# A change to a kernel

A Trainium2 kernel in Tile. Each change is traced through the code before it is run; then its result is given, and at the end why.

## The inputs

From the reference program:

~~~python
D_MODEL = 2048
BATCH = 1
SEQ = 256
DEPTH = 2
N_META = 16
N_A_LAYERS = DEPTH // 2
N_B_LAYERS = DEPTH - N_A_LAYERS
D_RNN = 5 * D_MODEL // 4
N_GATE_BLOCKS = 16
GATE_BLOCK = D_RNN // N_GATE_BLOCKS
CONV_WIDTH = 4
LRU_C = 8.0
HEAD_DIM = 128
N_DIFF_HEADS = D_MODEL // (2 * HEAD_DIM)
QK_WIDTH = 2 * N_DIFF_HEADS * HEAD_DIM
V_WIDTH = N_DIFF_HEADS * 2 * HEAD_DIM
D_FF = 4 * D_MODEL
ROPE_THETA = 10000.0
Q_BLOCK = 128
NORM_EPS = 1e-6
SUBLN_EPS = 1e-5
kernel_name = "yoco_rglru_diffattn_hybrid"
_drawn_inputs = setup_inputs
def setup_inputs(seed: int = 0) -> dict:
    key = jax.random.key(seed)
    ks = jax.random.split(key, 24)
    f32 = jnp.float32
    def nrm(k, shape, fan_in):
        return jax.random.normal(k, shape, f32) * (fan_in ** -0.5)
    def gain(k, shape):
        return 1.0 + 0.05 * jax.random.normal(k, shape, f32)
    u = jax.random.uniform(ks[10], (N_A_LAYERS, D_RNN), f32, minval=0.9, maxval=0.999)
    a0 = u ** (1.0 / LRU_C)
    a_lambda = jnp.log(a0) - jnp.log1p(-a0)
    return {
        "x": jax.random.normal(ks[0], (BATCH, SEQ, D_MODEL), f32),
        "meta_tokens": jax.random.normal(ks[1], (N_META, D_MODEL), f32),
        "a_norm_g": gain(ks[2], (N_A_LAYERS, D_MODEL)),
        "a_w_in": nrm(ks[3], (N_A_LAYERS, D_MODEL, 2 * D_RNN), D_MODEL),
        "a_conv_w": nrm(ks[4], (N_A_LAYERS, CONV_WIDTH, D_RNN), CONV_WIDTH),
        "a_conv_b": 0.02 * jax.random.normal(ks[5], (N_A_LAYERS, D_RNN), f32),
        "a_w_r": nrm(ks[6], (N_A_LAYERS, N_GATE_BLOCKS, GATE_BLOCK, GATE_BLOCK), GATE_BLOCK),
        "a_b_r": 0.02 * jax.random.normal(ks[7], (N_A_LAYERS, D_RNN), f32),
        "a_w_i": nrm(ks[8], (N_A_LAYERS, N_GATE_BLOCKS, GATE_BLOCK, GATE_BLOCK), GATE_BLOCK),
        "a_b_i": 0.02 * jax.random.normal(ks[9], (N_A_LAYERS, D_RNN), f32),
        "a_lambda": a_lambda,
        "a_w_out": nrm(ks[11], (N_A_LAYERS, D_RNN, D_MODEL), D_RNN),
        "kv_norm_g": gain(ks[12], (D_MODEL,)),
        "w_kv": nrm(ks[13], (D_MODEL, QK_WIDTH + V_WIDTH), D_MODEL),
        "b_norm_g": gain(ks[14], (N_B_LAYERS, D_MODEL)),
        "b_w_q": nrm(ks[15], (N_B_LAYERS, D_MODEL, QK_WIDTH), D_MODEL),
        "b_lambda": 0.1 * jax.random.normal(ks[16], (N_B_LAYERS, 4, HEAD_DIM), f32),
        "b_subln_g": gain(ks[17], (N_B_LAYERS, 2 * HEAD_DIM)),
        "b_w_o": nrm(ks[18], (N_B_LAYERS, V_WIDTH, D_MODEL), V_WIDTH),
        "mlp_norm_g": gain(ks[19], (DEPTH, D_MODEL)),
        "mlp_w1": nrm(ks[20], (DEPTH, D_MODEL, D_FF), D_MODEL),
        "mlp_w2": nrm(ks[21], (DEPTH, D_FF, D_MODEL), D_FF),
        "final_norm_g": gain(ks[22], (D_MODEL,)),
    }
def setup_inputs(seed=0):
    import zlib
    import numpy as np
    out = dict(_drawn_inputs(seed))
    spreads = {}
    factors = {'a_b_r': 8.0, 'a_b_i': 8.0, 'kv_norm_g': 2.716, 'b_norm_g': 6.325, 'b_subln_g': 3.041}
    for name, (base, spread) in spreads.items():
        noise = np.random.default_rng([zlib.crc32(name.encode()), seed]).standard_normal(out[name].shape)
        drawn = base * np.exp(spread * noise) if base else spread * noise
        out[name] = __import__('jax').numpy.asarray(drawn.astype(out[name].dtype))
    for name, factor in factors.items():
        out[name] = (out[name] * factor).astype(out[name].dtype)
    return out
~~~

## The kernel

This version passes the check below. Parts that the changes do not touch are left out, as marked.

~~~python
import math
from contextlib import ExitStack
import numpy as np
import concourse.bass as bass
import concourse.tile as tile
from concourse import mybir
from concourse._compat import with_exitstack
from concourse.masks import make_identity
F32 = mybir.dt.float32
F32R = mybir.dt.float32r
AF = mybir.ActivationFunctionType
ALU = mybir.AluOpType
AX = mybir.AxisListType
PSUM = bass.MemoryType.PSUM
P = 128
D = 2048
SEQ = 256
NM = 16
T = NM + SEQ
KT = D // P
DR = 2560
RT = DR // P
FF = 8192
NH = 8
HD = 128
NG = 4
GW = NG * P
EPS = 1e-6
SUB_EPS = 1e-5
LAMBDA_INIT = 0.8 - 0.6 * math.exp(-0.3 * 1)
NEG = -1.0e30
FCH = 8
NF = FF // (FCH * P)
GELU_C = math.sqrt(2.0 / math.pi)
WBUFS = 3
AHEAD = 2
WARM = 9
GO = [0, 0, 1, 2, 3]
GN = [2, 3, 3, 3, 2]
GC = [0, 256, 640, 1024, 1408]
GWIDTH = 1664
@with_exitstack
def trunk(ctx: ExitStack, tc: tile.TileContext, a: dict, out: bass.AP):
    nc = tc.nc
    const = ctx.enter_context(tc.tile_pool(name="const", bufs=1))
    wp = ctx.enter_context(tc.tile_pool(name="wp", bufs=WBUFS))
    up = ctx.enter_context(tc.tile_pool(name="up", bufs=2 * KT))
    gps = ctx.enter_context(tc.tile_pool(name="gps", bufs=5, space=PSUM))
    mps = ctx.enter_context(tc.tile_pool(name="mps", bufs=3, space=PSUM))
    ctx.enter_context(tc.manual_schedule())
    def f32(ap):
        return ap.bitcast(F32)
    def act_tile(name):
        return up.tile([P, 2, T], F32R, tag="u", name=name)
    def acc_tile():
        return gps.tile([P, 512], F32, tag="acc", name="acc")
    def misc_tile():
        return mps.tile([P, 512], F32, tag="misc", name="misc")
    ones = const.tile([P, P], F32, name="ones")
    nc.gpsimd.memset(ones, 1.0)
    ident = const.tile([P, P], F32, name="ident")
    make_identity(nc, ident)
    eps = const.tile([P, 1], F32, name="eps")
    nc.gpsimd.memset(eps, EPS)
    sub_eps = const.tile([P, 1], F32, name="sub_eps")
    nc.gpsimd.memset(sub_eps, SUB_EPS)
    hT = const.tile([P, KT, T], F32, name="hT")
    rs = const.tile([P, T], F32, name="rs")
    ssum = const.tile([P, T], F32, name="ssum")
    cosr = const.tile([P, T], F32, name="cosr")
    sinr = const.tile([P, T], F32, name="sinr")
    sp = const.tile([P, 2, RT], F32, name="sp")
    par = [const.tile([P, P], F32, name=f"par{i}") for i in range(4)]
    stage = []
    where = {}
    rows = [0, 0, 0, 0]
    def param(s, name, src, n, queue=None):
        (queue or nc.gpsimd).dma_start(stage[s][rows[s] : rows[s] + n, :], src.rearrange("(r p) -> r p", p=P))
        where[name] = (s, rows[s])
        rows[s] += n
    def col(name, i=0):
        s, r = where[name]
        return par[s][:, r + i : r + i + 1]
    def cols(name, n, i=0):
        s, r = where[name]
        return par[s][:, r + i : r + i + n]
    def place_params(s):
        yield
        pt = misc_tile()
        nc.tensor.transpose(pt[:, : rows[s]], stage[s][: rows[s], :], ident[: rows[s], : rows[s]])
        yield
        nc.vector.tensor_copy(out=par[s][:, : rows[s]], in_=pt[:, : rows[s]])
# ... lines 93 to 95 left out
    def plan_gemm(w, nk, k_base, n0):
        plan.extend((w, k_base + k0, n0) for k0 in range(0, nk, 4))
    def plan_mlp(layer):
        def first(f):
            for i in range(FCH // NG):
                plan_gemm(w1s[layer], KT, 0, f * FCH * P + i * GW)
        first(0)
        for f in range(NF):
            if f + 1 < NF:
                first(f + 1)
            for i in range(NG):
                plan_gemm(w2s[layer], FCH, f * FCH, i * GW)
    RNN_ORDER = (("x", 0), ("x", 1), ("g", 0), ("x", 2), ("g", 1), ("x", 3), ("g", 2), ("x", 4), ("g", 3), ("g", 4))
# ... lines 109 to 121 left out
    loads, splits, used = [], [], [0]
    def load_next(parts=1):
        if len(loads) == len(plan):
            return
        w, k0, n0 = plan[len(loads)]
        wt = wp.tile([P, 4, GW], F32, tag="w", name="wt")
        for q in range(parts):
            lo, hi = q * 4 // parts, (q + 1) * 4 // parts
            nc.sync.dma_start(
                wt[:, lo:hi, :],
                w[(k0 + lo) * P : (k0 + hi) * P, n0 : n0 + GW].rearrange("(kt p) n -> p kt n", p=P),
            )
        loads.append(wt)
    def split_next():
        h = len(splits)
        if h == 2 * len(plan):
            return
        src = loads[h // 2][:, 2 * (h % 2) : 2 * (h % 2) + 2, :]
        wh = wp.tile([P, 2, GW], F32R, tag="wh", name="wh")
        wl = wp.tile([P, 2, GW], F32R, tag="wl", name="wl")
        nc.scalar.copy(out=wh, in_=src)
        nc.vector.tensor_tensor(out=wl, in0=src, in1=f32(wh), op=ALU.subtract)
        splits.append((wh, wl))
        if h % 2:
            load_next()
    def gemm(w, xs, n, k_base, n0, evac, side=()):
        accs = [acc_tile()[:, :n] for _ in range(NG)]
        nk = len(xs)
        for i in range(nk // 2):
            h = used[0]
            assert plan[h // 2][1:] == (k_base + 4 * (i // 2), n0) and plan[h // 2][0] is w
            while len(splits) < min(h + 1 + AHEAD, 2 * len(plan)):
                split_next()
            wh, wl = splits[h]
            used[0] += 1
            turns()
            for f in side[i] if i < len(side) else ():
                begin(f)
            for j in range(NG):
                for kk in range(2):
                    k = 2 * i + kk
                    o = accs[j]
                    js = slice(j * P, (j + 1) * P)
                    x = xs[k]
                    nc.tensor.matmul(o, lhsT=wh[:, kk, js], rhs=x[:, 0, :n], start=k == 0, stop=False)
                    nc.tensor.matmul(o, lhsT=wh[:, kk, js], rhs=x[:, 1, :n], start=False, stop=False)
                    nc.tensor.matmul(o, lhsT=wl[:, kk, js], rhs=x[:, 0, :n], start=False, stop=k == nk - 1)
            turns()
        evac(accs)
    running = []
    def turns():
        running[:] = [g for g in running if next(g, running) is not running]
    def begin(f):
        g = f()
        if g is not None and next(g, running) is not running:
            running.append(g)
    def do(f, *args):
        return lambda: f(*args)
    def split_into(dsts, srcs, n):
        for dst, src in zip(dsts, srcs):
            nc.scalar.copy(out=dst[:, 0, :n], in_=src)
        for dst, src in zip(dsts, srcs):
            nc.vector.tensor_tensor(out=dst[:, 1, :n], in0=src, in1=f32(dst[:, 0, :n]), op=ALU.subtract)
    def scaled_inputs(ks, g, c0):
        n = T - c0
        us = [act_tile("u") for _ in ks]
        for u, k in zip(us, ks):
            nc.scalar.activation(out=u[:, 0, :n], in_=hT[:, k, c0:], func=AF.Copy, scale=col(g, k))
        for u, k in zip(us, ks):
            nc.vector.scalar_tensor_tensor(
                out=u[:, 1, :n], in0=hT[:, k, c0:], scalar=col(g, k), in1=f32(u[:, 0, :n]),
                op0=ALU.mult, op1=ALU.subtract,
            )
        return us
    def add_squares(pool, ks, c0):
        sqs = []
        for k in ks:
            sq = ssum if k == 0 else pool.tile([P, T], F32, tag="sq", name="sq", bufs=4)
            nc.scalar.activation(out=sq[:, c0:], in_=hT[:, k, c0:], func=AF.Square)
            sqs.append(sq)
        for k, sq in zip(ks, sqs):
            if k:
                nc.gpsimd.tensor_tensor(out=ssum[:, c0:], in0=ssum[:, c0:], in1=sq[:, c0:], op=ALU.add)
    def norm_scale(c0):
        yield
        pt = misc_tile()
        nc.tensor.matmul(pt[:, : T - c0], lhsT=ones, rhs=ssum[:, c0:], start=True, stop=True)
        yield
        nc.scalar.activation(out=rs[:, c0:], in_=pt[:, : T - c0], func=AF.Sqrt, scale=1.0 / D, bias=eps)
        yield
        yield
        nc.vector.reciprocal(out=rs[:, c0:], in_=rs[:, c0:])
    layer_a = ExitStack()
    gp = layer_a.enter_context(tc.tile_pool(name="gp", bufs=1))
    gstage = gp.tile([P, GWIDTH], F32, name="gstage")
    gh = gp.tile([P, GWIDTH], F32R, name="gh")
    gl = gp.tile([P, GWIDTH], F32R, name="gl")
    xps = [gp.tile([P, T + 3], F32, name=f"xp{i}") for i in range(4)]
    def load_gate(g, which):
        src = a[("a_w_r", "a_w_i")[which]][0]
        for b in range(4):
            lo = 160 * b
            while lo < 160 * (b + 1):
                i = lo // P
                hi = min(160 * (b + 1), (i + 1) * P)
                c = GC[i] + 160 * b - P * GO[i]
                nc.sync.dma_start(
                    gstage[lo - i * P : hi - i * P, c : c + 160], src[4 * g + b, lo - 160 * b : hi - 160 * b, :]
                )
                lo = hi
    with ExitStack() as ph:
        def row(name):
            return rp.tile([P, T], F32, tag="row", name=name, bufs=26)
        xr, xs, ge, gs, ys, gate, yt = {}, {}, {}, {}, {}, {}, []
        us = []
        inp = ExitStack()
        xin = inp.enter_context(tc.tile_pool(name="xin", bufs=4))
        tmp = inp.enter_context(tc.tile_pool(name="tmp0", bufs=1))
        stage += [tmp.tile([P, P], F32, name=f"stage{i}") for i in range(4)]
        sq = tmp.tile([P, 2, 4], F32, name="sq")
        nc.gpsimd.memset(gstage, 0.0)
        for xp in xps:
            nc.gpsimd.memset(xp[:, 0:3], 0.0)
        warm = misc_tile()
        for i in range(WARM):
            nc.tensor.matmul(warm[:, :P], lhsT=ones, rhs=ones, start=True, stop=True)
        param(3, "a_norm", a["a_norm_g"][0], KT, queue=nc.sync)
        xm = tmp.tile([NM, D], F32, name="xm")
        nc.sync.dma_start(xm, a["meta_tokens"])
        xts = []
        for c in range(KT // 4):
            cs = slice(c * GW, (c + 1) * GW)
            xt = xin.tile([P, 2, GW], F32, tag="xt", name="xt")
            nc.sync.dma_start(xt, a["x"][0][:, cs].rearrange("(t p) d -> p t d", p=P))
            xts.append(xt)
            if c == 0:
                load_next(parts=2)
        load_next()
        load_next()
        param(1, "conv_w", a["a_conv_w"][0].rearrange("j f -> (j f)"), 4 * RT)
        param(1, "conv_b", a["a_conv_b"][0], RT)
        param(1, "b_r", a["a_b_r"][0], RT)
        param(2, "b_i", a["a_b_i"][0], RT)
        param(2, "lam", a["a_lambda"][0], RT)
        param(0, "kv_norm", a["kv_norm_g"], KT)
        param(0, "b_norm", a["b_norm_g"][0], KT)
        param(0, "mlp0", a["mlp_norm_g"][0], KT)
        param(0, "mlp1", a["mlp_norm_g"][1], KT)
        param(0, "final", a["final_norm_g"], KT)
        param(0, "subln", a["b_subln_g"][0], 2)
        param(0, "b_lambda", a["b_lambda"][0].rearrange("i d -> (i d)"), 4)
        nc.gpsimd.dma_start(cosr, a["rope_cos"])
        nc.gpsimd.dma_start(sinr, a["rope_sin"])
        def turn_in(c, between=None):
            ks = range(4 * c, 4 * c + 4)
            yield
# ... lines 278 to 296 left out
        def token_squares(c):
            for t in range(2):
                junk = tmp.tile([P, GW], F32, tag="junk", name="junk", bufs=2)
                nc.scalar.activation(
                    out=junk, in_=xts[c][:, t, :], func=AF.Square, accum_out=sq[:, t, c : c + 1]
                )
        msq = tmp.tile([P, KT, NM], F32, name="msq")
        ms = tmp.tile([P, NM], F32, name="ms")
        one = tmp.tile([P, 2], F32, name="one")
        diag = tmp.tile([P, 2, P], F32, name="diag")
        def first_scale():
            nc.scalar.activation(out=msq, in_=hT[:, :, 0:NM], func=AF.Square)
            nc.vector.reduce_sum(out=one, in_=sq, axis=AX.X)
            nc.vector.reduce_sum(out=ms, in_=msq.rearrange("p k t -> p t k"), axis=AX.X)
            nc.scalar.activation(out=one, in_=one, func=AF.Sqrt, scale=1.0 / D, bias=eps)
            nc.vector.reciprocal(out=one, in_=one)
            for t in range(2):
                nc.vector.tensor_scalar(
                    out=diag[:, t, :], in0=ident, scalar1=one[:, t : t + 1], scalar2=None, op0=ALU.mult
                )
        def spread_scale():
            yield
            pt = misc_tile()
            nc.tensor.matmul(pt[:, :NM], lhsT=ones, rhs=ms, start=True, stop=False)
            for t in range(2):
                nc.tensor.matmul(
                    pt[:, NM + t * P : NM + (t + 1) * P], lhsT=ones, rhs=diag[:, t, :], start=False, stop=t == 1
                )
            nc.scalar.activation(out=ms, in_=pt[:, :NM], func=AF.Sqrt, scale=1.0 / D, bias=eps)
            nc.vector.tensor_copy(out=rs[:, NM:], in_=pt[:, NM:T])
            nc.vector.reciprocal(out=rs[:, :NM], in_=ms)
        def decay():
            lam = cols("lam", RT)
            lt = [rp.tile([P, RT], F32, name=f"lt{i}", bufs=1) for i in range(4)]
# ... lines 331 to 337 left out
            for m in range(15, 1, -2):
                nc.vector.scalar_tensor_tensor(
                    out=lt[3], in0=lt[3], scalar=1.0 / m, in1=lt[2], op0=ALU.add, op1=ALU.mult
                )
            nc.vector.scalar_tensor_tensor(
                out=lt[3], in0=lt[3], scalar=1.0, in1=lt[1], op0=ALU.add, op1=ALU.mult
            )
            nc.vector.tensor_scalar(out=lt[0], in0=lam, scalar1=-1.0, scalar2=0.0, op0=ALU.mult, op1=ALU.max)
            nc.vector.scalar_tensor_tensor(
                out=lt[3], in0=lt[3], scalar=2.0, in1=lt[0], op0=ALU.mult, op1=ALU.add
            )
            nc.vector.tensor_scalar(out=sp[:, 0, :], in0=lt[3], scalar1=8.0, scalar2=None, op0=ALU.mult)
            nc.vector.tensor_scalar(out=sp[:, 1, :], in0=lt[3], scalar1=-8.0, scalar2=None, op0=ALU.mult)
        def evac_x(accs):
            for xp, acc in zip(xps, accs):
                nc.vector.tensor_tensor(out=xp[:, 3:], in0=acc, in1=rs, op=ALU.mult)
        def conv(base, js):
            for j in js:
                t = base + j
                xr[t] = row("xr")
                nc.scalar.activation(
                    out=xr[t], in_=xps[j][:, 0:T], func=AF.Identity, scale=col("conv_w", t), bias=col("conv_b", t)
                )
            for j in js:
                t = base + j
                for q in range(1, 4):
                    nc.vector.scalar_tensor_tensor(
                        out=xr[t], in0=xps[j][:, q : q + T], scalar=col("conv_w", q * RT + t), in1=xr[t],
                        op0=ALU.mult, op1=ALU.add,
                    )
        def split_x(ts):
            for t in ts:
                xs[t] = rp.tile([P, 2, T], F32R, tag="xs", name="xs", bufs=5)
            split_into([xs[t] for t in ts], [xr[t] for t in ts], T)
        def split_gate():
            nc.scalar.copy(out=gh, in_=gstage)
            nc.gpsimd.tensor_tensor(out=gl, in0=gstage, in1=f32(gh), op=ALU.subtract)
        def gates(g, which):
            yield
            pts = {}
            for j in range(5):
                pts[j] = misc_tile()
                ins = [i for i in range(5) if GO[i] <= j < GO[i] + GN[i]]
                for i in ins:
# ... lines 382 to 393 left out
        def squash(g, which, j, pts):
            s = gate[which, j] = row("gate")
            nc.scalar.activation(
                out=s, in_=pts.pop(j)[:, :T], func=AF.Sigmoid, bias=col(("b_r", "b_i")[which], 5 * g + j)
            )
            if which:
                nc.gpsimd.tensor_tensor(out=s, in0=s, in1=xr.pop(5 * g + j), op=ALU.mult)
        def powers(g, js):
            for j in js:
                t = 5 * g + j
                gate[2, j] = row("a")
                nc.scalar.activation(out=gate[2, j], in_=gate[0, j], func=AF.Exp, scale=sp[:, 1, t : t + 1])
                nc.scalar.activation(out=gate[0, j], in_=gate[0, j], func=AF.Tanh, scale=sp[:, 0, t : t + 1])
        def one_minus_square(js):
            a2 = {}
            for j in js:
                a2[j] = row("a2")
                nc.scalar.activation(out=a2[j], in_=gate[2, j], func=AF.Square)
            for j in js:
                nc.vector.scalar_tensor_tensor(
                    out=gate[0, j], in0=a2[j], scalar=1.0, in1=gate[0, j], op0=ALU.add, op1=ALU.mult
                )
        def roots():
            for j in range(5):
                nc.scalar.activation(out=gate[0, j], in_=gate[0, j], func=AF.Sqrt)
            for j in range(5):
                nc.gpsimd.tensor_tensor(out=gate[1, j], in0=gate[0, j], in1=gate[1, j], op=ALU.mult)
        def scan(g):
            for j in range(5):
                nc.vector.tensor_tensor_scan(
                    out=gate[0, j], data0=gate[2, j], data1=gate[1, j], initial=0.0, op0=ALU.mult, op1=ALU.add
                )
                ys[5 * g + j] = gate[0, j]
        def evac_g(base):
            def evac(accs):
                for j, acc in enumerate(accs):
                    ge[base + j] = row("ge")
                    nc.vector.tensor_tensor(out=ge[base + j], in0=acc, in1=rs, op=ALU.mult)
            return evac
        def gelu_in(base):
            for t in range(base, base + NG):
                gs[t] = row("gs")
                nc.scalar.activation(out=gs[t], in_=ge[t], func=AF.Square)
            for t in range(base, base + NG):
                nc.vector.tensor_scalar(
                    out=gs[t], in0=gs[t], scalar1=0.044715, scalar2=1.0, op0=ALU.mult, op1=ALU.add
                )
            for t in range(base, base + NG):
                nc.gpsimd.tensor_tensor(out=gs[t], in0=gs[t], in1=ge[t], op=ALU.mult)
        def gelu_out(base):
            for t in range(base, base + NG):
                nc.scalar.activation(out=gs[t], in_=gs[t], func=AF.Tanh, scale=GELU_C)
            for t in range(base, base + NG):
                nc.vector.scalar_tensor_tensor(
                    out=ge[t], in0=gs.pop(t), scalar=1.0, in1=ge[t], op0=ALU.add, op1=ALU.mult
                )
        def finish(upto):
            ts = range(len(yt), upto)
            for t in ts:
                nc.vector.scalar_tensor_tensor(
                    out=ge[t], in0=ys.pop(t), scalar=0.5, in1=ge[t], op0=ALU.mult, op1=ALU.mult
                )
            new = [act_tile("y") for _ in ts]
            split_into(new, [ge.pop(t) for t in ts], T)
            yt.extend(new)
        def gemm_x(i, side):
            gemm(w_in, us, T, 0, DR + i * GW, evac_x, side)
        def gemm_g(i, side):
            gemm(w_in, us, T, 0, i * GW, evac_g(NG * i), side)
        for _ in place_params(3):
            pass
        for _ in turn_in(0, split_next):
# ... lines 466 to 469 left out
            def __len__(self):
                return KT
        us = Lazy(us)
        gemm_x(0, [
            [do(turn_in, 1)], [], [do(turn_in, 2), do(token_squares, 0)], [do(token_squares, 1)],
            [do(turn_in, 3), do(token_squares, 2)], [do(token_squares, 3), do(place_params, 1)],
            [do(first_scale), do(place_params, 2)], [do(spread_scale), do(place_params, 0)],
        ])
        turns()
        inp.close()
        load_gate(0, 0)
        rp = ph.enter_context(tc.tile_pool(name="rp", bufs=2))
        A, B = range(0, 2), range(2, 4)
        gemm_x(1, [
            [do(conv, 0, A)], [do(conv, 0, B)], [do(decay)], [do(split_gate)], [do(split_x, range(0, 2))],
            [do(split_x, range(2, 4)), do(load_gate, 0, 1)],
        ])
        for g in range(4):
            lo, hi = 5 * g, 5 * g + 5
            have = NG * (g + 1)
            last = g == 3
            gemm_g(g, [
                [do(scan, g - 1)] if g else [], [do(conv, have, A)], [do(conv, have, B)],
                [do(split_x, range(lo, have))] if g else [], [do(split_x, range(have, hi)), do(gates, g, 0)], [],
                [do(split_gate)] + ([] if last else [do(load_gate, g + 1, 0)]),
                [do(finish, have - 4)] if g else [],
            ])
            (gemm_g if last else gemm_x)(g + 1 if last else g + 2, [
                [do(gelu_in, NG * g), do(gates, g, 1)], [], [do(gelu_out, NG * g)],
                [do(powers, g, range(0, 2))], [do(powers, g, range(2, 4))],
                [do(powers, g, range(4, 5)), do(one_minus_square, range(0, 3))],
                [do(one_minus_square, range(3, 5))] + ([] if last else [do(split_gate), do(load_gate, g + 1, 1)]),
                [do(roots)],
            ])
        us = Lazy()
        def evac_h(base):
            def evac(accs):
                ks = range(base, base + NG)
                for k, acc in zip(ks, accs):
                    nc.vector.tensor_tensor(out=hT[:, k, :], in0=hT[:, k, :], in1=acc, op=ALU.add)
                us.extend(scaled_inputs(ks, "mlp0", 0))
                add_squares(rp, ks, 0)
            return evac
        yl = yt
        class LazyY:
            def __len__(self):
                return RT
            def __getitem__(self, i):
                return yl[i]
        for i in range(NG):
            gemm(w_out, LazyY(), T, 0, i * GW, evac_h(NG * i), [
                [do(scan, 3), do(gelu_in, 16)], [do(finish, 14)], [do(gelu_out, 16)], [do(finish, 16)],
                [do(finish, 18)], [do(finish, RT)],
            ] if i == 0 else ())
    layer_a.close()
    def mlp(layer, c0, us, evac_last):
        n = T - c0
        w1, w2 = w1s[layer], w2s[layer]
        with tc.tile_pool(name=f"mp{layer}", bufs=NG) as mp:
            def first(f):
                hid = []
                def evac(accs):
                    zs = [mp.tile([P, T], F32, tag="z", name="z")[:, :n] for _ in accs]
                    qs = [mp.tile([P, T], F32, tag="q", name="q")[:, :n] for _ in accs]
                    for z, acc in zip(zs, accs):
                        nc.vector.tensor_tensor(out=z, in0=acc, in1=rs[:, c0:], op=ALU.mult)
                    for z, q in zip(zs, qs):
                        nc.vector.scalar_tensor_tensor(out=q, in0=z, scalar=0.0, in1=z, op0=ALU.max, op1=ALU.mult)
                    hs = [act_tile("hid") for _ in accs]
                    split_into(hs, qs, n)
                    hid.extend(hs)
                for i in range(FCH // NG):
                    side = [[], [], [do(norm_scale, c0)]] if f == 0 and i == 0 else ()
                    gemm(w1, us, n, 0, f * FCH * P + i * GW, evac, side)
                return hid
            def second(f, hid):
                for i in range(NG):
                    def evac(accs):
                        ks = range(NG * i, NG * (i + 1))
                        for k, acc in zip(ks, accs):
                            h = hT[:, k, c0:]
                            nc.vector.tensor_tensor(out=h, in0=h, in1=acc, op=ALU.add)
                        if f == NF - 1:
                            evac_last(mp, ks)
                    gemm(w2, hid, n, f * FCH, i * GW, evac)
            pending = first(0)
            for f in range(NF):
                hid = pending
                if f + 1 < NF:
                    pending = first(f + 1)
                second(f, hid)
    uq = []
    def after_mlp0(mp, ks):
        uq.extend(scaled_inputs(ks, "b_norm", 0))
        add_squares(mp, ks, 0)
    mlp(0, 0, us, after_mlp0)
    with ExitStack() as ph:
        ap_ = ph.enter_context(tc.tile_pool(name="ap", bufs=2))
        identr = ap_.tile([P, P], F32R, name="identr", bufs=1)
        mask = ap_.tile([P, 2, 2, P], F32R, name="mask", bufs=1)
        msrc = ap_.tile([P, 2, P], F32, name="msrc", bufs=1)
        lp = ap_.tile([P, 2], F32, name="lp", bufs=1)
        nlam = ap_.tile([P, 1], F32, name="nlam", bufs=1)
        sg = ap_.tile([P, 2], F32, name="sg", bufs=1)
        def prepare():
            nc.gpsimd.memset(msrc, 0.0)
            nc.gpsimd.affine_select(
                out=msrc[:, 1, :], in_=msrc[:, 1, :], pattern=[[-1, P]], compare_op=ALU.is_ge, fill=NEG,
                base=0, channel_multiplier=1,
            )
            nc.vector.tensor_copy(out=identr, in_=ident)
            for b in range(2):
                nc.vector.tensor_copy(out=mask[:, 0, b, :], in_=msrc[:, 1, :])
                nc.vector.tensor_copy(out=mask[:, 1, b, :], in_=msrc[:, b, :])
            lv = cols("b_lambda", 4).rearrange("p (i j) -> p i j", j=2)
            nc.vector.tensor_tensor(out=lp, in0=lv[:, :, 0], in1=lv[:, :, 1], op=ALU.mult)
            yield
            pt = misc_tile()
            nc.tensor.matmul(pt[:, :2], lhsT=ones, rhs=lp, start=True, stop=True)
            yield
            nc.scalar.activation(out=lp, in_=pt[:, :2], func=AF.Exp)
            nc.vector.scalar_tensor_tensor(
                out=nlam, in0=lp[:, 1:2], scalar=-LAMBDA_INIT, in1=lp[:, 0:1], op0=ALU.add, op1=ALU.subtract
            )
            nc.vector.tensor_scalar(
                out=sg, in0=cols("subln", 2), scalar1=1.0 - LAMBDA_INIT, scalar2=None, op0=ALU.mult
            )
        def scale_rope():
            yield from norm_scale(0)
            nc.vector.tensor_tensor(out=cosr, in0=cosr, in1=rs, op=ALU.mult)
            nc.vector.tensor_tensor(out=sinr, in0=sinr, in1=rs, op=ALU.mult)
        def rope(dsts, accs, c0):
            n = T - c0
            t1s = [ap_.tile([P, T], F32, tag="rt", name="rt", bufs=4)[:, :n] for _ in accs]
            for dst, acc, t1 in zip(dsts, accs, t1s):
                nc.scalar.copy(out=t1[0:64], in_=acc[64:128])
                nc.scalar.copy(out=t1[64:128], in_=acc[0:64])
                nc.vector.tensor_tensor(out=dst, in0=acc, in1=cosr[:, c0:], op=ALU.mult)
            for dst, t1 in zip(dsts, t1s):
                nc.vector.tensor_tensor(out=t1, in0=t1, in1=sinr[:, c0:], op=ALU.mult)
                nc.gpsimd.tensor_tensor(out=dst, in0=dst, in1=t1, op=ALU.add)
        qt, uk = {}, Lazy()
        for i in range(NG):
            def evac_q(accs):
                qs = [ap_.tile([P, SEQ], F32, tag="q", name="q", bufs=KT) for _ in accs]
                rope(qs, accs, NM)
                for j, q in enumerate(qs):
                    qt[NG * i + j] = q
            def more_uk(i=i):
                uk.extend(scaled_inputs(range(NG * i, NG * (i + 1)), "kv_norm", 0))
            side = [[], [], [scale_rope] if i == 0 else [], [more_uk], [], [prepare] if i == 1 else []]
            gemm(w_q, [u[:, :, NM:] for u in uq], SEQ, 0, i * GW, evac_q, side)
        def scores(h, kt, b, st):
            e = NM + (b + 1) * P
            scale = 1.0 / math.sqrt(HD)
            sm = ap_.tile([P, 4], F32, tag="sm", name="sm", bufs=4)
# ... lines 626 to 648 left out
            for c in range(2):
                p = ap_.tile([P, T], F32, tag="p", name="p", bufs=6)
# ... lines 651 to 656 left out
        def blend(h, b, st):
            e = NM + (b + 1) * P
            pr, sm = st[h, b]
            nc.vector.reciprocal(out=sm[:, 2:4], in_=sm[:, 2:4])
            nc.vector.tensor_tensor(out=sm[:, 3:4], in0=sm[:, 3:4], in1=nlam, op=ALU.mult)
            nc.scalar.activation(out=pr[0][:, :e], in_=pr[0][:, :e], func=AF.Copy, scale=sm[:, 2:3])
            nc.vector.scalar_tensor_tensor(
                out=pr[0][:, :e], in0=pr[1][:, :e], scalar=sm[:, 3:4], in1=pr[0][:, :e],
                op0=ALU.mult, op1=ALU.add,
            )
        def turn(h, b, st, at):
            if b == 0:
                at[h] = (
                    ap_.tile([NM, SEQ], F32, tag="atm", name="atm"),
                    ap_.tile([P, SEQ], F32, tag="at0", name="at0"),
                    ap_.tile([P, P], F32, tag="at1", name="at1"),
# ... lines 673 to 684 left out
            if b:
                nc.scalar.copy(out=at[h][2], in_=tp[:, 2 * P : 3 * P])
        def place_v(j, vt, vs3):
            yield
            tp = misc_tile()
            nc.tensor.transpose(tp[:NM, 0:P], vt[j][:, 0:NM], ident)
            nc.tensor.transpose(tp[:, P : 2 * P], vt[j][:, NM : NM + P], ident)
            nc.tensor.transpose(tp[:, 2 * P : 3 * P], vt[j][:, NM + P : T], ident)
            yield
            js = slice(j * P, (j + 1) * P)
            nc.scalar.copy(out=vs3[0][:, js], in_=tp[:NM, 0:P])
            nc.scalar.copy(out=vs3[1][:, js], in_=tp[:, P : 2 * P])
            nc.vector.tensor_copy(out=vs3[2][:, js], in_=tp[:, 2 * P : 3 * P])
        def weigh(h, at, vs3, st):
# ... lines 699 to 702 left out
            for v in range(2):
                c = 2 * (h % 2) + v
                vs = slice(c * P, (c + 1) * P)
                nc.tensor.matmul(po[:, v, :], lhsT=vm[:, vs], rhs=atm, start=v == 0, stop=False)
                nc.tensor.matmul(po[:, v, :], lhsT=v0[:, vs], rhs=at0, start=False, stop=False)
                nc.tensor.matmul(po[:, v, P:], lhsT=v1[:, vs], rhs=at1, start=False, stop=v == 1)
            yield
            sq = ap_.tile([P, 2, SEQ], F32, tag="osq", name="osq")
            nc.scalar.activation(out=sq, in_=po, func=AF.Square)
            nc.vector.tensor_tensor(out=sq[:, 0, :], in0=sq[:, 0, :], in1=sq[:, 1, :], op=ALU.add)
            st[h] = po, sq
        def sub_norm(h, st):
            yield
            po, sq = st[h]
            ss = misc_tile()
            nc.tensor.matmul(ss[:, :SEQ], lhsT=ones, rhs=sq[:, 0, :], start=True, stop=True)
            yield
            ro = ap_.tile([P, SEQ], F32, tag="ro", name="ro")
            nc.scalar.activation(out=ro, in_=ss[:, :SEQ], func=AF.Sqrt, scale=1.0 / (2 * HD), bias=sub_eps)
            yield
            yield
            nc.vector.reciprocal(out=ro, in_=ro)
            ofs = []
            for v in range(2):
                of = ap_.tile([P, SEQ], F32, tag="of", name="of")
                nc.vector.scalar_tensor_tensor(
                    out=of, in0=po[:, v, :], scalar=sg[:, v : v + 1], in1=ro, op0=ALU.mult, op1=ALU.mult
                )
                ofs.append(of)
            os_ = [act_tile("o") for v in range(2)]
            split_into(os_, ofs, SEQ)
            ot.extend(os_)
        ot = Lazy()
        after_v = ()
        for pair in range(NH // 2):
            kt, vt, st, at = {}, {}, {}, {}
            def evac_k(accs):
                ks = [ap_.tile([P, T], F32, tag="k", name="k", bufs=6) for _ in accs]
                rope(ks, accs, 0)
                for j, k in enumerate(ks):
                    kt[NG * pair + j] = k
            def evac_v(accs):
                for j, acc in enumerate(accs):
                    vt[j] = ap_.tile([P, T], F32, tag="vt", name="vt", bufs=4)
                    nc.vector.tensor_tensor(out=vt[j], in0=acc, in1=rs, op=ALU.mult)
            gemm(w_kv, uk, T, 0, pair * GW, evac_k, after_v)
            h0, h1 = 2 * pair, 2 * pair + 1
            def B(h, b):
                return do(blend, h, b, st)
            def S(h, b):
                return do(scores, h, kt, b, st)
            def R(h, b):
                return do(turn, h, b, st, at)
            gemm(w_kv, uk, T, 0, D + pair * GW, evac_v, [
                [], [S(h0, 0)], [S(h0, 1)], [B(h0, 0), S(h1, 0)], [B(h0, 1), R(h0, 0), S(h1, 1)],
                [B(h1, 0), R(h0, 1)], [B(h1, 1), R(h1, 0)], [R(h1, 1)],
            ])
            vs3 = (
                ap_.tile([NM, GW], F32, tag="vm", name="vm", bufs=1),
                ap_.tile([P, GW], F32, tag="v0", name="v0", bufs=1),
                ap_.tile([P, GW], F32, tag="v1", name="v1", bufs=1),
            )
            after_v = [
                [do(place_v, 0, vt, vs3), do(place_v, 1, vt, vs3)], [do(place_v, 2, vt, vs3), do(place_v, 3, vt, vs3)],
                [do(weigh, h0, at, vs3, st)], [do(weigh, h1, at, vs3, st), do(sub_norm, h0, st)],
                [do(sub_norm, h1, st)],
            ]
        us = Lazy()
        for i in range(NG):
            def evac_o(accs):
                ks = range(NG * i, NG * (i + 1))
                for k, acc in zip(ks, accs):
                    h = hT[:, k, NM:]
                    nc.vector.tensor_tensor(out=h, in0=h, in1=acc, op=ALU.add)
                us.extend(scaled_inputs(ks, "mlp1", NM))
                add_squares(ap_, ks, NM)
            gemm(w_o, ot, SEQ, 0, i * GW, evac_o, after_v if i == 0 else ())
    with tc.tile_pool(name="fp", bufs=1) as fp:
        osb = fp.tile([P, 2, D], F32, name="osb")
        def after_mlp1(mp, ks):
            fs = []
            for k in ks:
                f = mp.tile([P, T], F32, tag="z", name="f")
                nc.scalar.activation(out=f[:, :SEQ], in_=hT[:, k, NM:], func=AF.Copy, scale=col("final", k))
                fs.append(f)
            add_squares(mp, ks, NM)
            if ks[-1] < KT - 1:
                begin(do(turn_out, ks, fs))
            else:
                for _ in turn_out(ks, fs):
                    pass
        def turn_out(ks, fs):
            yield
            yield
            for k, f in zip(ks, fs):
                tp = misc_tile()
                for t in range(2):
                    nc.tensor.transpose(tp[:, t * P : (t + 1) * P], f[:, t * P : (t + 1) * P], ident)
                nc.vector.tensor_copy(
                    out=osb[:, :, k * P : (k + 1) * P], in_=tp[:, : 2 * P].rearrange("p (t q) -> p t q", t=2)
                )
        mlp(1, NM, us, after_mlp1)
        rt = fp.tile([P, 2], F32, name="rt")
        pt = misc_tile()
        for t in range(2):
            nc.tensor.matmul(
                pt[:, 2 * t : 2 * t + 2], lhsT=ssum[:, NM + t * P : NM + (t + 1) * P], rhs=ones[:, 0:2],
                start=True, stop=True,
            )
        nc.scalar.activation(
            out=rt, in_=pt[:, 0:4].rearrange("p (t i) -> p t i", i=2)[:, :, 0], func=AF.Sqrt,
            scale=1.0 / D, bias=eps,
        )
        nc.vector.reciprocal(out=rt, in_=rt)
        for c in range(2):
            for t in range(2):
                cs = slice(c * D // 2, (c + 1) * D // 2)
                if t == 0:
                    nc.vector.tensor_scalar_mul(osb[:, t, cs], osb[:, t, cs], rt[:, t : t + 1])
                else:
                    nc.scalar.activation(out=osb[:, t, cs], in_=osb[:, t, cs], func=AF.Copy, scale=rt[:, t : t + 1])
                nc.sync.dma_start(out[0][t * P : (t + 1) * P, cs], osb[:, t, cs])
def _rope_tables():
    freq = np.arange(0, HD, 2, dtype=np.float32) / np.float32(HD)
    inv = (np.float32(1.0) / (np.float32(10000.0) ** freq)).astype(np.float32)
    ang = inv[:, None] * np.arange(T, dtype=np.float32)[None, :]
    cos, sin = np.cos(ang).astype(np.float32), np.sin(ang).astype(np.float32)
    return np.concatenate([cos, cos]), np.concatenate([-sin, sin])
_INS = [
# ... lines 832 to 835 left out
def kernel(**inputs):
# ... lines 837 to 842 left out
    for name, v in given.items():
        arrays[f"in_{name}"] = v
        args[name] = nc.dram_tensor(f"in_{name}", v.shape, mybir.dt.from_np(v.dtype), kind="ExternalInput").ap()
    out = nc.dram_tensor("out_0", (1, SEQ, D), F32, kind="ExternalOutput").ap()
# ... lines 847 to 851 left out
~~~

## The check

Each version is built for the chip and then run in the instruction-level simulator with its race detector on. The run must end, and the outputs must be finite and agree with the reference within bounds. A version can fail by a data race, a semaphore race, a deadlock, NaN or inf, wrong values, a read of memory that it has not written, or a refusal by the build. The simulator fills memory that was never written with NaN and refuses most reads of bytes that still belong to an earlier tile. Tile gives a tile its slot at its first write; tiles of one tag take their slots in the order in which the code first writes them, while other ready work may be reordered; a deadlock over slots is found when the kernel is built. The race detector takes semaphore waits and drains, with what follows from them, as order. Queue order serves between TensorE's matmuls and transposes, except in the row-tile case below; on another engine it does not order a compute instruction's write after an earlier compute instruction's read, whatever the distance. It also counts as data races, when nothing orders them, two engines on one PSUM bank and 32-partition quadrant, reads included; two matmuls from different row tiles of one tiling mode into one bank and quadrant; and two Pool instructions in which different Q7 cores both read or both write the same 16 partitions, the cores being counted from each operand's start partition. A wait on an engine's compute instruction covers its earlier compute instructions. Most reads of SBUF or PSUM bytes last written under another tensor's name are refused, padding included.

## Change 1, to the kernel above

~~~diff
--- before.py
+++ after.py
@@ -150,13 +150,15 @@
         for i in range(nk // 2):
             h = used[0]
             assert plan[h // 2][1:] == (k_base + 4 * (i // 2), n0) and plan[h // 2][0] is w
+            while len(splits) <= h:
+                split_next()
+            turns()
+            for f in side[i] if i < len(side) else ():
+                begin(f)
             while len(splits) < min(h + 1 + AHEAD, 2 * len(plan)):
                 split_next()
             wh, wl = splits[h]
             used[0] += 1
-            turns()
-            for f in side[i] if i < len(side) else ():
-                begin(f)
             for j in range(NG):
                 for kk in range(2):
                     k = 2 * i + kk
@@ -254,10 +256,8 @@
             xt = xin.tile([P, 2, GW], F32, tag="xt", name="xt")
             nc.sync.dma_start(xt, a["x"][0][:, cs].rearrange("(t p) d -> p t d", p=P))
             xts.append(xt)
-            if c == 0:
-                load_next(parts=2)
-        load_next()
-        load_next()
+            if c < 3:
+                load_next(parts=2 if c == 0 else 1)
         param(1, "conv_w", a["a_conv_w"][0].rearrange("j f -> (j f)"), 4 * RT)
         param(1, "conv_b", a["a_conv_b"][0], RT)
         param(1, "b_r", a["a_b_r"][0], RT)
@@ -352,19 +352,26 @@
             for xp, acc in zip(xps, accs):
                 nc.vector.tensor_tensor(out=xp[:, 3:], in0=acc, in1=rs, op=ALU.mult)
         def conv(base, js):
+            taps = {}
             for j in js:
                 t = base + j
                 xr[t] = row("xr")
                 nc.scalar.activation(
                     out=xr[t], in_=xps[j][:, 0:T], func=AF.Identity, scale=col("conv_w", t), bias=col("conv_b", t)
                 )
-            for j in js:
-                t = base + j
-                for q in range(1, 4):
+                taps[j] = row("tap")
+                nc.scalar.activation(
+                    out=taps[j], in_=xps[j][:, 1 : 1 + T], func=AF.Copy, scale=col("conv_w", RT + t)
+                )
+            for q in range(2, 4):
+                for j in js:
+                    t = base + j
                     nc.vector.scalar_tensor_tensor(
                         out=xr[t], in0=xps[j][:, q : q + T], scalar=col("conv_w", q * RT + t), in1=xr[t],
                         op0=ALU.mult, op1=ALU.add,
                     )
+            for j in js:
+                nc.gpsimd.tensor_tensor(out=xr[base + j], in0=xr[base + j], in1=taps[j], op=ALU.add)
         def split_x(ts):
             for t in ts:
                 xs[t] = rp.tile([P, 2, T], F32R, tag="xs", name="xs", bufs=5)
@@ -408,7 +415,7 @@
             a2 = {}
             for j in js:
                 a2[j] = row("a2")
-                nc.scalar.activation(out=a2[j], in_=gate[2, j], func=AF.Square)
+                nc.gpsimd.tensor_tensor(out=a2[j], in0=gate[2, j], in1=gate[2, j], op=ALU.mult)
             for j in js:
                 nc.vector.scalar_tensor_tensor(
                     out=gate[0, j], in0=a2[j], scalar=1.0, in1=gate[0, j], op0=ALU.add, op1=ALU.mult
@@ -489,17 +496,18 @@
             have = NG * (g + 1)
             last = g == 3
             gemm_g(g, [
-                [do(scan, g - 1)] if g else [], [do(conv, have, A)], [do(conv, have, B)],
-                [do(split_x, range(lo, have))] if g else [], [do(split_x, range(have, hi)), do(gates, g, 0)], [],
+                [do(conv, have, A)], [do(scan, g - 1)] if g else [], [do(conv, have, B)],
+                [do(split_x, range(lo, have))] if g else [], [do(split_x, range(have, hi)), do(gates, g, 0)],
+                [do(finish, have - 6)] if g else [],
                 [do(split_gate)] + ([] if last else [do(load_gate, g + 1, 0)]),
                 [do(finish, have - 4)] if g else [],
             ])
             (gemm_g if last else gemm_x)(g + 1 if last else g + 2, [
                 [do(gelu_in, NG * g), do(gates, g, 1)], [], [do(gelu_out, NG * g)],
                 [do(powers, g, range(0, 2))], [do(powers, g, range(2, 4))],
-                [do(powers, g, range(4, 5)), do(one_minus_square, range(0, 3))],
-                [do(one_minus_square, range(3, 5))] + ([] if last else [do(split_gate), do(load_gate, g + 1, 1)]),
-                [do(roots)],
+                [do(powers, g, range(4, 5)), do(one_minus_square, range(0, 4))],
+                [] if last else [do(split_gate), do(load_gate, g + 1, 1)],
+                [do(one_minus_square, range(4, 5)), do(roots)],
             ])
         us = Lazy()
         def evac_h(base):
@@ -518,7 +526,7 @@
                 return yl[i]
         for i in range(NG):
             gemm(w_out, LazyY(), T, 0, i * GW, evac_h(NG * i), [
-                [do(scan, 3), do(gelu_in, 16)], [do(finish, 14)], [do(gelu_out, 16)], [do(finish, 16)],
+                [do(gelu_in, 16), do(finish, 14)], [do(scan, 3)], [do(gelu_out, 16)], [do(finish, 16)],
                 [do(finish, 18)], [do(finish, RT)],
             ] if i == 0 else ())
     layer_a.close()
@@ -584,6 +592,8 @@
             lv = cols("b_lambda", 4).rearrange("p (i j) -> p i j", j=2)
             nc.vector.tensor_tensor(out=lp, in0=lv[:, :, 0], in1=lv[:, :, 1], op=ALU.mult)
             yield
+            yield
+            yield
             pt = misc_tile()
             nc.tensor.matmul(pt[:, :2], lhsT=ones, rhs=lp, start=True, stop=True)
             yield
@@ -715,13 +725,29 @@
             yield
             po, sq = st[h]
             ss = misc_tile()
-            nc.tensor.matmul(ss[:, :SEQ], lhsT=ones, rhs=sq[:, 0, :], start=True, stop=True)
-            yield
-            ro = ap_.tile([P, SEQ], F32, tag="ro", name="ro")
-            nc.scalar.activation(out=ro, in_=ss[:, :SEQ], func=AF.Sqrt, scale=1.0 / (2 * HD), bias=sub_eps)
-            yield
-            yield
+            for b in range(2):
+                nc.tensor.matmul(
+                    ss[:, 2 * b : 2 * b + 2], lhsT=sq[:, 0, b * P : (b + 1) * P], rhs=ones[:, 0:2],
+                    start=b == 0, stop=b == 1,
+                )
+            yield
+            ro = ap_.tile([P, 2], F32, tag="ro", name="ro")
+            diag = ap_.tile([P, 2, P], F32, tag="diag", name="diag")
+            nc.scalar.activation(
+                out=ro, in_=ss[:, 0:4].rearrange("p (b i) -> p b i", i=2)[:, :, 0], func=AF.Sqrt,
+                scale=1.0 / (2 * HD), bias=sub_eps,
+            )
             nc.vector.reciprocal(out=ro, in_=ro)
+            for b in range(2):
+                nc.vector.tensor_scalar(
+                    out=diag[:, b, :], in0=ident, scalar1=ro[:, b : b + 1], scalar2=None, op0=ALU.mult
+                )
+            yield
+            spread = misc_tile()[:, :SEQ]
+            nc.tensor.matmul(spread, lhsT=ones, rhs=diag.rearrange("p b q -> p (b q)"), start=True, stop=True)
+            yield
+            ro = ap_.tile([P, SEQ], F32, tag="rof", name="rof")
+            nc.scalar.copy(out=ro, in_=spread)
             ofs = []
             for v in range(2):
                 of = ap_.tile([P, SEQ], F32, tag="of", name="of")
@@ -754,8 +780,8 @@
             def R(h, b):
                 return do(turn, h, b, st, at)
             gemm(w_kv, uk, T, 0, D + pair * GW, evac_v, [
-                [], [S(h0, 0)], [S(h0, 1)], [B(h0, 0), S(h1, 0)], [B(h0, 1), R(h0, 0), S(h1, 1)],
-                [B(h1, 0), R(h0, 1)], [B(h1, 1), R(h1, 0)], [R(h1, 1)],
+                [], [], [S(h0, 0)], [S(h0, 1)], [B(h0, 0), S(h1, 0)], [B(h0, 1), R(h0, 0), S(h1, 1)],
+                [B(h1, 0), R(h0, 1)], [B(h1, 1), R(h1, 0)],
             ])
             vs3 = (
                 ap_.tile([NM, GW], F32, tag="vm", name="vm", bufs=1),
@@ -763,7 +789,7 @@
                 ap_.tile([P, GW], F32, tag="v1", name="v1", bufs=1),
             )
             after_v = [
-                [do(place_v, 0, vt, vs3), do(place_v, 1, vt, vs3)], [do(place_v, 2, vt, vs3), do(place_v, 3, vt, vs3)],
+                [R(h1, 1), do(place_v, 0, vt, vs3), do(place_v, 1, vt, vs3)], [do(place_v, 2, vt, vs3), do(place_v, 3, vt, vs3)],
                 [do(weigh, h0, at, vs3, st)], [do(weigh, h1, at, vs3, st), do(sub_norm, h0, st)],
                 [do(sub_norm, h1, st)],
             ]
@@ -779,36 +805,53 @@
             gemm(w_o, ot, SEQ, 0, i * GW, evac_o, after_v if i == 0 else ())
     with tc.tile_pool(name="fp", bufs=1) as fp:
         osb = fp.tile([P, 2, D], F32, name="osb")
+        last_sq = []
         def after_mlp1(mp, ks):
+            last = ks[-1] == KT - 1
             fs = []
             for k in ks:
+                if last:
+                    sq = mp.tile([P, T], F32, tag="lsq", name="lsq")
+                    nc.scalar.activation(out=sq[:, NM:], in_=hT[:, k, NM:], func=AF.Square)
+                    last_sq.append(sq)
                 f = mp.tile([P, T], F32, tag="z", name="f")
                 nc.scalar.activation(out=f[:, :SEQ], in_=hT[:, k, NM:], func=AF.Copy, scale=col("final", k))
                 fs.append(f)
-            add_squares(mp, ks, NM)
             if ks[-1] < KT - 1:
+                add_squares(mp, ks, NM)
                 begin(do(turn_out, ks, fs))
             else:
-                for _ in turn_out(ks, fs):
-                    pass
+                last_fs.extend(fs)
+        last_fs = []
         def turn_out(ks, fs):
             yield
             yield
-            for k, f in zip(ks, fs):
-                tp = misc_tile()
+            tps = []
+            for i, f in enumerate(fs):
+                if i % 2 == 0:
+                    tps.append(misc_tile())
                 for t in range(2):
-                    nc.tensor.transpose(tp[:, t * P : (t + 1) * P], f[:, t * P : (t + 1) * P], ident)
+                    o = (2 * t + i % 2) * P
+                    nc.tensor.transpose(tps[-1][:, o : o + P], f[:, t * P : (t + 1) * P], ident)
+            yield
+            for i, tp in enumerate(tps):
+                k = ks[2 * i]
                 nc.vector.tensor_copy(
-                    out=osb[:, :, k * P : (k + 1) * P], in_=tp[:, : 2 * P].rearrange("p (t q) -> p t q", t=2)
+                    out=osb[:, :, k * P : (k + 2) * P], in_=tp.rearrange("p (t q) -> p t q", t=2)
                 )
         mlp(1, NM, us, after_mlp1)
         rt = fp.tile([P, 2], F32, name="rt")
         pt = misc_tile()
+        parts = [ssum] + last_sq
         for t in range(2):
-            nc.tensor.matmul(
-                pt[:, 2 * t : 2 * t + 2], lhsT=ssum[:, NM + t * P : NM + (t + 1) * P], rhs=ones[:, 0:2],
-                start=True, stop=True,
-            )
+            ts = slice(NM + t * P, NM + (t + 1) * P)
+            for i, part in enumerate(parts):
+                nc.tensor.matmul(
+                    pt[:, 2 * t : 2 * t + 2], lhsT=part[:, ts], rhs=ones[:, 0:2],
+                    start=t == 0 and i == 0, stop=t == 1 and i == len(parts) - 1,
+                )
+        for _ in turn_out(range(KT - NG, KT), last_fs):
+            pass
         nc.scalar.activation(
             out=rt, in_=pt[:, 0:4].rearrange("p (t i) -> p t i", i=2)[:, :, 0], func=AF.Sqrt,
             scale=1.0 / D, bias=eps,
~~~

### Trace

1. Hunks in order.
 - `gemm`: the side work and `turns()` move ahead of the look-ahead splits; tags `w`, `wh`, `wl`.
 - Input loads: the three `load_next` calls interleave with the `xt` loads.
 - `conv`: one `row("tap")` per tile, tap 1 on ScalarE, the sum on Pool; tag `row`, 26 slots.
 - `one_minus_square`: the square moves to Pool, SBUF only.
 - Group loop: `scan` goes after `conv(have, A)`, `finish(have - 6)` is added, and `one_minus_square` runs on four rows, then one.
 - `w_out` side list: `gelu_in(16)`, `finish(14)`, and `scan(3)` a trip later.
 - `prepare`: two more yields.
 - `sub_norm`: a narrow sum, `diag`, a `spread` misc bank, tags `ro`, `diag`, `rof`.
 - Attention list shifts one trip; `R(h1, 1)` goes into `after_v`.
 - Tail: `lsq` tiles, paired transposes, the last `turn_out` after `mlp` returns.

2. Do the splits overrun three slots? At trip h the first loop guarantees tile h, and the second reaches h+2. Tile h+2 takes the slot of tile h-1, whose matmuls were issued in the previous trip. At the end `min(..., 2 * len(plan))` stops it. Closed. The loads still number three (`c < 3`), matching the three `w` slots.

3. Are the taps well formed? `xps[j][:, 1 : 1 + T]` ends at 273, inside T+3 = 275. `col("conv_w", RT + t)` is the q = 1 column, and `range(2, 4)` does the other two. The Pool add reads two SBUF rows, legal. The arithmetic is the same sum in another order. Closed apart from slots.

4. Slots of tag `row` at g = 0. Before the loop xr0..3 are live: 4. `conv(4, A)` and `conv(4, B)` bring xr to 8, taps being transient. `gates(0, 0)` adds 5: 13. `evac_g(0)` adds 4: 17. `gelu_in(0)` adds 4: 21. `gates(0, 1)` adds five gate rows and consumes xr0..4, peak 22, net 21. `gelu_out` ends four gs: 17. `powers` adds five: 22. `one_minus_square(range(0, 4))` needs four a2 rows before the first is consumed: 26. It fits exactly.

5. g = 1. At trip 0 the live rows are gates 15, ge0..3, xr5..7: 22. `conv(8, A)` writes xr8, tap, xr9, tap: 26, exact. The taps end, leaving 24. `scan(0)` then ends gate[1] and gate[2], ten rows: 14. `conv(8, B)` leaves 16, gates 21. `finish(2)` and `finish(4)` end eight: 13. `evac_g(4)` gives 17, and the second gemm again reaches 22 plus 4. Group 2 repeats it with ys8, ys9, xr15 in the balance: 2+1+15+4 = 22.

6. g = 3, the last. `conv(16, A)` reaches 26, `scan(2)` brings 14, conv B 16, gates 21. `finish(10)` and `finish(12)` end ge8..11 and ys8..11: 13. `evac_g(12)`: 17. `gemm_g(4)` with its sides returns to 22: gate rows 15, ge12..15, ys12..14, no xr. Its `evac_g(16)` adds ge16..19: 26. Every slot is occupied, and each of these rows still has a later reader.

7. What comes next? The old list began `[do(scan, 3), do(gelu_in, 16)]`; scan ended ten rows, so gs16..19 found slots (16 + 4 = 20). The new list begins `[do(gelu_in, 16), do(finish, 14)], [do(scan, 3)]`. `gelu_in(16)` writes gs16 with `nc.scalar.activation(out=gs[t], in_=ge[t], func=AF.Square)` as a 27th row. Which instruction could give a slot?
 - ge12, ge13, ys12 and ys13 end in `finish(14)`, whose first instruction is a VectorE `scalar_tensor_tensor`.
 - gate[1] and gate[2] end in `scan(3)`, on VectorE.
 - ge14, ge15 and ys14 end in later `finish` calls, and ge16..19 later still.

8. Can VectorE reach those? Between them and the Square lie the four `nc.vector.tensor_scalar` of `gelu_in(16)`, which read gs16..19. In code order on VectorE they precede both `finish(14)` and `scan(3)`. The chain is: Square of gs16 needs a slot; the slot needs VectorE's `finish(14)` or `scan(3)`; those stand behind VectorE's read of gs16; that read needs the Square. The circle closes if each engine keeps its code order, which `tc.manual_schedule()` suggests. A scheduler free to lift `scan(3)` over the blocked read would escape, since its operands are ready. Every other pool count in this code, such as the 26 here and 32 in `up`, just covers the code-order peak.

9. Misc banks in `sub_norm`. Assuming `weigh` yields once before its matmuls (partly left out), trip 4's closing turn holds po0, po1, spread0 and asks for ss1: four for three slots. The slot comes from `nc.scalar.copy(out=ro, in_=spread)`, which depends only on an earlier TensorE matmul and on nothing behind ss1. ss1 merely waits. The two narrow matmuls share a bank with `start=b == 0`: as the Trainium skill's PSUM page says, a write with the bit clear overwrites, so the second pair of columns is right.

10. Attention shift. `R(h1, 1)` is built in the same pair's iteration, so it binds that pair's `st` and `at`; `weigh` follows at trips 2 and 3. The insides of `turn` are left out. The two extra yields in `prepare` still finish within the w_q gemms, before `nlam` is read. Closed.

11. Tail. `turn_out` packs offset (2t + i%2)·128, four 128-column pieces in one 512-column bank; the copy to `osb` matches `(t q)` with q of 256. The sums use `ssum` for k = 0..11 plus four `lsq`, all written from column NM. `last_fs` and `last_sq` are in pool `mp`, which closes when `mlp` returns, and they are read afterwards. The Trainium skill does not say what happens to such a read; only `rt`, eight bytes a partition in `fp`, is allocated between. A second risk, not decided here.

12. Weighing. The row count at the start of the `w_out` gemm needs 30 against 26, with the freeing instructions behind the waiting one on the same engine. That is the firmest fault and would be met when slots are assigned in the build. The closed-pool reads are a weaker possibility. The forecast is a deadlock over `row` slots.

Verdict before the run: it deadlocks (chance of passing: 11 in 100).

### Result

The version deadlocked.

~~~text
DeadlockException: Deadlock detected!
Tile gs_3840 (needed by I-3841, InstActivation from kernel.py::443) is waiting for a slot of tag 'row' of pool 'rp' (bufs=26); all of that tag's slots are held by a_3642, a_3645, a_3678, a_3681, a_3712, gate_2587, gate_2599, gate_2608, gate_3328, gate_3330, gate_3332, gate_3344, gate_3353, gate_3544, gate_3547, gate_3550, gate_3563, gate_3573, ge_3461, ge_3463, ge_3465, ge_3467, ge_3828, ge_3830, ge_3832, ge_3834.
Tile wt_3901 (needed by I-3902, InstDMACopy from kernel.py::130) is waiting for a slot of tag 'w' of pool 'wp' (bufs=3); all of that tag's slots are held by wt_3652, wt_3731, wt_3802.
If the tiles on a line above must be live at the same time, raise bufs= for their tag or give some of them another tag.
  line 890, in kernel: with tile.TileContext(nc) as tc:
~~~

## Trying a fix

Steps 6 to 8 found this. The 26 holders are five `a`, thirteen `gate`, ge12..15 (`ge_3461` to `ge_3467`) and ge16..19 (`ge_3828` to `ge_3834`); `gs_3840` is gs16. The `wt_3901` line follows. `finish(14)` must precede `gelu_in(16)`; `scan(3)` may stay later.

~~~diff
--- before.py
+++ after.py
@@ -527,5 +527,5 @@
         for i in range(NG):
             gemm(w_out, LazyY(), T, 0, i * GW, evac_h(NG * i), [
-                [do(gelu_in, 16), do(finish, 14)], [do(scan, 3)], [do(gelu_out, 16)], [do(finish, 16)],
+                [do(finish, 14), do(gelu_in, 16)], [do(scan, 3)], [do(gelu_out, 16)], [do(finish, 16)],
                 [do(finish, 18)], [do(finish, RT)],
             ] if i == 0 else ())
~~~

`finish(14)` takes no row and reads only ge12, ge13, ys12 and ys13, all ready. It ends those four, so 26 falls to 22 and gs16..19 fill exactly 26. `scan(3)` then ends ten. In `up`, sixteen `u` and fourteen `y` stay within 32. The main risk is hidden in the tail, where `last_fs` and `last_sq` are read after pool `mp` closes; the exact row count is a smaller one. Chance of passing: 74 in 100.

The patched version passed the check.

The run confirms that placing `finish(14)` first cures the fault for the check; the patched version was not run on a chip. `scan(3)` keeps its later trip. The "must precede" written before the run is too strong: the first kernel's `[do(scan, 3), do(gelu_in, 16)]` passed with `finish(14)` later. `conv(have, A)` ahead of `scan` still fills all 26 slots.

## Why change 1 failed

What decides the case is the rule stated with the check: a tile gets its slot at its first write, and a deadlock over slots is found in the build. Before the change, `[do(scan, 3), do(gelu_in, 16)]` protected these lines, since `scan(3)` ended ten rows first: 16 were left, and `gelu_in(16)` made 20.

On a chip. The build stops while the instructions are being ordered, so no program exists and nothing reaches a chip.

The trace in hindsight. Steps 6 to 8 decided it, and their row counts hold, as do those of steps 4 and 5.

Step 11's "only `rt`" is false: `pt = misc_tile()` is also taken before the reads, though in PSUM. `rt` itself is first written by the Sqrt coded after those reads, so under the first-write rule it takes no slot between.

Step 8's "Every other pool count" is false as a generalisation: step 9 itself counts four misc tiles for three slots. Its doubt about a scheduler "free to lift `scan(3)`" is settled by the message. Step 9 rests on left-out `weigh` lines for po0 and po1.

The second risk named, reads of `last_fs` and `last_sq` after `mp` closes, stands in the patched version too, so it is no failure in this check; so does step 9's shortage of misc banks.

To carry over. When a change moves a step that writes new tiles of a nearly full tag ahead of the step that frees tiles of it, count the live slots at that point, and check whether the freeing instructions stand behind, or otherwise wait for, an instruction that uses the new tiles.
